# A change to a kernel

A Trainium2 kernel in raw Bass. Each change is traced through the code before it is run; then its result is given, and at the end why.

## The inputs

From the reference program:

~~~python
D_MODEL = 1024
BATCH = 1
SEQ = 256
DEPTH = 2
EPS = 1e-6
NEG_INF = -1e30
HEAD_DIM = 64
ATT_HEADS = 8
ATT_WIDTH = ATT_HEADS * HEAD_DIM
MOBA_BLOCK = 256
MOBA_TOPK = 3
MOBA_Q_CHUNK = 32
ROPE_THETA = 10000.0
CONV_WIDTH = 256
CONV_GROUPS = 4
CONV_KERNEL = 31
GLA_HEADS = 4
GLA_DK = 64
GLA_DV = 64
GLA_KWIDTH = GLA_HEADS * GLA_DK
GLA_VWIDTH = GLA_HEADS * GLA_DV
GLA_GATE_RANK = 16
GLA_TAU = 16.0
GLA_CHUNK = 64
MIX_WIDTH = ATT_WIDTH + CONV_WIDTH + GLA_VWIDTH
IN_WIDTH = 3 * ATT_WIDTH + 2 * CONV_WIDTH + 2 * GLA_KWIDTH + 2 * GLA_VWIDTH + GLA_GATE_RANK
D_FF = 2816
FFN_RES = 0.5
N_MOD = 9
DEPTH_2 = 4
N_MIXERS = 3
MEM_LEN = 256
DA_HEADS = 8
DA_QK_DIM = 64
DA_V_DIM = 2 * DA_QK_DIM
Q_BLOCK = 128
REL_BUCKETS = 32
REL_MAX_DIST = 128
HG_EXPAND = 128
HG_HEADS = D_MODEL // HG_EXPAND
HG_V_DIM = D_MODEL // HG_HEADS
HG_CHUNK = 64
SG_CHUNK = 128
SG_GROUPS = 8
SG_WIDTH = D_MODEL
SG_GROUP_DIM = SG_WIDTH // SG_GROUPS
CA_HEADS = 4
CA_HEAD_DIM = D_MODEL // CA_HEADS
def setup_inputs(seed=0):
    out = dict(first_inputs(seed))
    for name, value in second_inputs(seed + 1).items():
        if name != "x":
            out[name + "_2"] = value
    return out
def setup_inputs(seed=0):
    import zlib
    import numpy as np
    out = dict(_drawn_inputs(seed))
    spreads = {}
    factors = {'ffn1_norm': 2.807,
     'q_norm': 8.0,
     'k_norm': 8.0,
     'conv_b': 2.83,
     'conv_norm_g': 2.887,
     'conv_norm_b': 5.801,
     'gla_gate_b': 5.476,
     'gla_out_norm': 5.093,
     'ffn2_norm': 3.195,
     'norm_cross_2': 8.0,
     'norm_mem_2': 8.0,
     'norm_final_2': 2.819,
     'da_lk1_2': 3.573,
     'da_lk2_2': 6.297,
     'da_subln_2': 3.188,
     'hg_lower_bounds_2': 5.121,
     'hg_onorm_2': 6.033,
     'sg_vnorm_2': 8.0}
    for name, (base, spread) in spreads.items():
        noise = np.random.default_rng([zlib.crc32(name.encode()), seed]).standard_normal(out[name].shape)
        drawn = base * np.exp(spread * noise) if base else spread * noise
        out[name] = __import__('jax').numpy.asarray(drawn.astype(out[name].dtype))
    for name, factor in factors.items():
        out[name] = (out[name] * factor).astype(out[name].dtype)
    return out
~~~

## The kernel

This version passes the check below. Parts that the changes do not touch are left out, as marked.

~~~python
from contextlib import ExitStack
from itertools import chain, cycle
import numpy as np
import concourse.bass as bass
from concourse import mybir
F32 = mybir.dt.float32
F32R = mybir.dt.float32r
I32 = mybir.dt.int32
ALU = mybir.AluOpType
ACT = mybir.ActivationFunctionType
AX = mybir.AxisListType
P = 128
D = 1024
KT = D // P
S = 256
# ... lines 16 to 18 left out
DFF = 2816
STEPS = DFF // 256
# ... lines 21 to 28 left out
ADA_BUFS = 4
# ... lines 30 to 96 left out
class Stage:
    def __init__(self, kind, i=None, gain=None, ready=None, bank=None, mod=None, source=None, free=None,
                 pos=None, reads=None, modnorm=None, units=None, src=None, name=None, l=None, mixer=None,
                 uses=None, ada=None, last=None, gn=None, heads=None, masked=None, pairs=None, tree=None,
# ... lines 101 to 103 left out
        self.i, self.gain, self.ready, self.bank = i, gain, ready, bank
        self.mod, self.source, self.free, self.pos = mod, source, free, pos
        self.reads, self.modnorm, self.units, self.src = reads, modnorm, units, src
        self.name, self.l, self.mixer, self.uses = name, l, mixer, uses
        self.ada, self.last, self.gn, self.heads = ada, last, gn, heads
        self.masked, self.pairs, self.tree, self.rope = masked, pairs, tree, rope
        self.j, self.layer, self.n, self.h, self.early, self.late = j, layer, n, h, early, late
        self.add, self.defer, self.turn, self.then, self.out = add, defer, turn, then, out
# ... lines 112 to 118 left out
class Unit:
    def __init__(self, pos, slot, use, read, what, cols=256, token_major=False, bank=True, b=None):
        self.pos, self.slot, self.use, self.read, self.bank = pos, slot, use, read, bank
        self.what, self.cols, self.token_major = what, cols, token_major
        self.b = slot if b is None else b
class Plan:
# ... lines 125 to 130 left out
    def unit(self, src, size, what, cols=256, token_major=False, bank=True, b=None):
        s = self.slot
        b = s if b is None else b
        u = Unit(len(self.stream), s, self.uses[s], self.reads[b], what, cols, token_major, bank, b)
        self.stream.append((s, self.uses[s], src, size))
        self.uses[s] += 1
        self.reads[b] += bank
        self.slot = (s + 1) % SLOTS
        return u
    def columns(self, w, c0, n, what, token_major=False, cols=256, bank=True):
        view = w.rearrange("(k p) m -> p k m", p=P)
        return [self.unit(view[:, :, c0 + 256 * i:c0 + 256 * i + cols], KT * cols, (what, i), cols, token_major, bank)
                for i in range(n)]
    def column(self, w, c0, what, i, b, token_major=False, cols=256, bank=True):
        view = w.rearrange("(k p) m -> p k m", p=P)
        return self.unit(view[:, :, c0 + 256 * i:c0 + 256 * i + cols], KT * cols, (what, i), cols, token_major, bank, b)
    def banks_beside(self, keys):
        beside = sorted({0, 1, 2, 3} - {u.b for u in keys}, reverse=True)
        first = 1 - beside[1] if beside[1] < 2 else 0
        return chain(beside, cycle((first, 1 - first)))
    def ffn(self, w_in, w_out):
        s = self.slot
        a_view = w_in.rearrange("(k p) m -> p k m", p=P)
        st = Stage(kind="ffn", uses=list(self.uses), reads=list(self.reads), pos=len(self.stream))
        st.slots = [(s + i) % SLOTS for i in range(SLOTS)]
        def ab(j):
            for half in (0, 1):
                c0 = half * DFF + 256 * j
                self.unit(a_view[:, :, c0:c0 + 256], UNIT, None)
        def out(j):
            for t in (2 * j, 2 * j + 1):
                self.unit(w_out[P * t:P * (t + 1), :], D, None, bank=False)
        ab(0)
        self.slot = s
        for j in range(1, STEPS):
            ab(j)
            out(j - 1)
        out(STEPS - 1)
        return st
def build(nc, a, out):
    ctx = ExitStack()
    with ctx:
# ... lines 173 to 206 left out
        ps = ctx.enter_context(nc.psum_tensor("ps", [P, 8, 512], F32))
# ... lines 208 to 230 left out
        ada_acc, ada_raw = work(3584, 4, 256), work(4608, ADA_BUFS, KT, 256)
# ... lines 232 to 274 left out
        q = {n: sem(n) for n in (
            "const_in const_rest mem_in token_in rows_first rows_in misc_in line_out bias_out aux_in "
            "rows_turned misc_turned bias_mm vec_copied tok_turned tok_copied pro_v pro_s c_ready "
            "ada_sum ada_red ada_col "
# ... lines 279 to 286 left out
        ada_landed = [sem(f"ada_landed{i}") for i in range(ADA_BUFS)]
# ... lines 288 to 314 left out
        H_DONE = [LEAD - 1 + sum(H_FILL[:g]) // 2 for g in range(len(H_FILL) + 1)]
        plan = Plan()
        stages = plan.stages
        tally = dict.fromkeys("add defer norm modnorm ffn gn heads masked pairs tree rope project out diff".split(), 0)
# ... lines 319 to 322 left out
        def norm(name, i, ready, bank, mod=None, source=None):
            st = Stage(kind="norm", i=take("norm"), gain=(name, KT * i), ready=ready, bank=bank, mod=mod,
                       source=source, free=last_use[0], pos=len(plan.stream), reads=list(plan.reads),
                       modnorm=take("modnorm", mod is not None))
# ... lines 327 to 331 left out
            stages.append(Stage(kind="project", units=units, src=src, name=name, l=l, free=()))
            return units
        def out_project(w, mod=None, banks=None):
            units = [plan.column(w, 0, "out", n, banks[n] if banks else plan.slot) for n in range(4)]
            last_use[0] = units[-1]
            stages.append(Stage(kind="out", mixer=stages[-1], units=units, mod=mod, i=take("out")))
            return [(read[u.b], u.read + 1) for u in units]
        def ffn(w_in, w_out, mod=None, ada=None):
            st = plan.ffn(w_in, w_out)
            st.i, st.mod, st.ada = take("ffn"), mod, ada
            b = st.slots[1]
            last_use[0] = Unit(0, b, st.uses[b] + STEPS - 1, 0, None)
            stages.append(st)
            return [(q["x_new"], 4 * st.i + p + 1) for p in range(4)]
        stages.append(Stage(kind="prologue"))
        norm("norm_mem_2", 0, [(q["tok_copied"], p + 1) for p in range(4)], 2, source="mem")
        stages.append(Stage(kind="start"))
# ... lines 349 to 355 stand in the diff
                     for n, (name, c0, i, cols) in enumerate(MIX_ORDER)]
            last_use[0] = units[-1]
            stages.append(Stage(kind="mix1", l=l, units=units, last=units[-1], gn=take("gn", 5), heads=take("heads", 8),
                                masked=take("masked", 8), pairs=take("pairs", 4), rope=take("rope", 4),
                                reads=list(plan.reads)))
            mixed = stages[-1]
            ready = out_project(a["mix_w_out"][l], mod=(l, 1), banks=(1, 2, 0, 3))
            mixed.out = stages[-1]
            norm("ffn2_norm", l, ready, 4, mod=(l, 2))
            ready = ffn(a["ffn2_w_in"][l], a["ffn2_w_out"][l], mod=(l, 2), ada=(32, 10 * (2,)) if l == 0 else None)
        for i in range(DEPTH2):
            wkv = a["ca_w_kv_2"][i]
            pos = len(plan.stream)
            keys = plan.columns(wkv, 0, 2, "xk")
            st = norm("norm_mix_2", i, ready, 4)
            st.early, st.add, st.pos = True, take("add"), pos
            keys = project("cross", keys, src="mem")
# ... lines 373 to 412 left out
            ready = out_project(w_out)
            pos = len(plan.stream)
            kunits = plan.columns(wkv, 512, 2, "xk2")
            st = norm("norm_cross_2", i, ready, 4)
# ... lines 417 to 423 left out
            ready = out_project(a["ca_w_o_2"][i])
            out_stage = stages[-1]
            out_stage.then = norm("norm_ffn_2", i, ready, 4)
            out_stage.then.defer, out_stage.then.add = take("defer"), take("add")
            ready = ffn(a["ffn_w_gu_2"][i], a["ffn_w_down_2"][i])
            stages[-1].defer, stages[-1].late = out_stage.then.defer, out_stage.then
        norm("norm_final_2", 0, ready, 2, source="final")
        stages.append(Stage(kind="final"))
        current = None
        for st in stages:
            if st.kind == "norm" and st.source is None:
                current = st.i
            st.h = current
        scaled_norms = [st for st in stages if st.kind == "norm" and st.defer is None]
        for turn, st in enumerate(scaled_norms):
# ... lines 439 to 455 left out
                while at[0] < n_stream and at[0] <= pos + far:
                    s, use, _, size = plan.stream[at[0]]
                    if last.get(s, -1) >= max(pos, 0):
                        return
                    split(s, use, size)
                    last[s] = at[0]
                    at[0] += 1
            return ahead
        def tiles4(v, cols, keep=slice(None)):
            return v.rearrange("p (c t) -> p c t", t=cols)[:, keep, :]
        def gate_parts(j):
            return (ghi[:, :, :], glo[:, :, :]) if j < STEPS - 1 else (fhi[:, 0:2, :], flo[:, 0:2, :])
        def ffn_pos(st, j):
            base = st.pos + 2 + 4 * (j - 1)
            return (st.pos, st.pos + 1, None, None) if j == 0 else (base, base + 1, base + 2, base + 3)
        def Lane_conv_s(l, k):
# ... lines 472 to 480 stand in the diff
            m = st.mixer
            if m.kind == "mix1":
                if k >= 6:
                    return q["gla_lo"], m.l + 1
                return (q["values_lo"], m.pairs + k + 1) if k < 4 else (q["conv_lo"], m.l + 1)
            if m.kind == "hgrn":
                return q["tree_lo"], tree_base(m.tree) + k // 2 + 1
            if m.kind == "sgu":
                return q["sgu_lo"], k // 2 + 1
            return q["values_lo"], m.pairs + k // 2 + 1
        def out_bank(st, n):
            b = st.units[n].b
            if st.mixer.kind == "mix1":
                return 6 if n == 3 else b
            taken = {"diff": (2, 3), "cross": (3,)}.get(st.mixer.kind, ())
            return 5 if n == 0 and b in taken else b
# ... lines 497 to 525 left out
        def _(sp):
            sent = [0]
            def load(semaphore, dst, src):
                sp.dma_start(dst, src).then_inc(semaphore, 16)
            def stream(upto):
                while sent[0] < min(upto, n_stream):
                    s, use, src, size = plan.stream[sent[0]]
                    if use == 0:
                        sp.wait_ge(*((q["tok_turned"], 4), (q["tok_turned"], 8), (q["norm_t"], 8),
                                     (q["line_out"], 16))[s])
                    if use > 0:
                        sp.wait_ge(hi_done[s], use)
                    if use > 0:
                        sp.wait_ge(lo_done[s], use)
                    dst = raw[:, s, 0:size]
                    if size == D:
                        load(landed[s], dst, src)
                    else:
                        load(landed[s], dst.rearrange("p (k m) -> p k m", k=KT), src)
# ... lines 545 to 551 stand in the diff
                view = a["ada_w"][l].rearrange("(k p) m -> p k m", p=P)
                load(ada_landed[u % ADA_BUFS], ada_raw[:, u % ADA_BUFS], view[:, :, 256 * w:256 * (w + 1)])
            for st in stages:
                if st.kind == "prologue":
                    c = a["constants"]
                    load(q["const_in"], con[:, 0:N_FIRST], c[:, 0:N_FIRST])
                    for name in FIRST_ROWS:
                        load_row(load, q["rows_first"], name)
                    load(q["mem_in"], tok_mem, a["mem_2"].rearrange("o (t p) d -> p (o t) d", p=P))
                    for u in range(2):
                        ada(u)
                    for u in range(2, ADA_BUFS):
                        ada(u)
                    load(q["token_in"], tok_x, a["x"].rearrange("o (t p) d -> p (o t) d", p=P))
                    for u in range(4, 6):
                        ada(u)
                    stream(1)
                    for u in range(6, 8):
                        ada(u)
                    stream(2)
                    sp.wait_ge(*PRO.at(0, "line"))
                    load(q["line_out"], line, bias_line[0:8, :])
                elif st.kind == "ffn":
                    stream(st.pos + 2)
                    if st.ada:
                        u, per = st.ada
# ... lines 578 to 584 stand in the diff
                            u += per[j]
                            if (st.i, j) == (0, 6):
                                c = a["constants"]
                                load(q["const_rest"], con[:, N_FIRST:], c[:, N_FIRST:N_RESIDENT])
# ... lines 589 to 594 stand in the diff
                        sp.wait_ge(q["bias_out"], 16)
                        src = bass.AP(tensor=scratch.tensor, offset=scratch.offset + P - 1,
                                      ap=[[8 * 384 - 1, P], [384, 8], [1, S]])
                        load(q["aux_in"], d_bias, src)
                    if st.kind == "sgu":
                        sp.wait_ge(q["ffn_lo"], STEPS * 5 + 1)
                        load(q["aux_in"], s_w, a["sg_w_s_2"][0].rearrange("g t s -> t g s"))
                        load(q["aux_in"], s_bias, a["sg_b_s_2"][0].partition_broadcast(P))
                    if st.kind == "out" and st.mixer.kind == "mix1" and st.mixer.l == 0:
                        sp.wait_ge(q["line_out"], 16)
                        load(q["bias_out"], scratch.rearrange("r h c -> r (h c)"),
                             line.rearrange("(o h) c -> o (h c)", o=1).broadcast_to([P, 8 * 384]))
                    stream(st.units[-1].pos + 1)
                elif st.kind == "final":
                    o = out.rearrange("o (t p) d -> p (o t) d", p=P)
                    for t in range(ST):
                        sp.wait_ge(q["final_c"], 4 * (t + 1))
# ... lines 612 to 628 left out
        def _(act):
# ... lines 630 to 667 left out
            def norm(st):
# ... lines 669 to 672 left out
                for p in range(4):
                    act.wait_ge(*st.ready[p])
                    if st.defer is not None:
# ... lines 676 to 680 left out
                if st.early or st.defer is not None:
# ... lines 682 to 688 left out
                if st.source == "final" or st.defer is not None:
                    return
                if st.free and st.source is None:
                    act.wait_ge(used[st.free.slot], st.free.use + 1)
                hi = mhi if st.source == "mem" else hhi
                for k in range(KT):
                    act.wait_ge(q["norm_t"], 8 * st.turn + k + 1)
                    if st.mod is None:
                        f(hi[:, k, :], norm_x[:, k, :], ACT.Copy).then_inc(q["norm_hi"], 1)
                    else:
                        l, n = st.mod
# ... lines 700 to 703 left out
            def ffn(st):
                A, B, _, O1 = st.slots
                lo0 = STEPS * st.i
                for j in range(STEPS):
                    pa, pb, o0, o1 = ffn_pos(st, j)
                    ahead(pa)
                    if st.defer is not None:
                        act.wait_ge(read[A], st.reads[A] + j + 1)
                        f(silu_a, silu_a, ACT.Silu).then_inc(q["ffn_silu"], 1)
                    else:
                        act.wait_ge(used[A], st.uses[A] + j + 1)
                        if st.reads[B] + j > 0:
                            act.wait_ge(read[B], st.reads[B] + j)
                        f(silu_a, ps[:, A, :], ACT.Silu).then_inc(read[A], 1)
                    ahead(pb)
                    if j:
                        ahead(o1, AHEAD if j < STEPS - 1 else 2)
                    act.wait_ge(read[B], st.reads[B] + j + 1)
                    if j < STEPS - 1 and st.uses[O1] + j > 0:
                        act.wait_ge(used[O1], st.uses[O1] + j)
                    f(gate_parts(j)[0], product, ACT.Copy).then_inc(q["ffn_hi"], 1)
                    if (st.i, j) == (0, 8):
                        rope_tables()
                    if (st.i, j) == (3, 1):
                        f(lam[:, 8:12], lam[:, 4:8], ACT.Exp).then_inc(q["c_ready"], 1)
                    if (st.i, j) == (3, 5):
                        act.wait_ge(*PRO.at(0, "mx_d"))
                        f(lb[:, 8:12, :], lb[:, 4:8, :], ACT.Exp).then_inc(q["c_ready"], 1)
                ahead(ffn_pos(st, STEPS)[3] - 2, 2)
# ... lines 733 to 1030 left out
            run = dict(prologue=prologue, start=start, norm=norm, ffn=ffn, project=project, mix1=mix1, diff=diff,
# ... lines 1032 to 1035 left out
        def _(dve):
# ... lines 1037 to 1050 left out
            def first_columns(st):
# ... lines 1052 to 1054 left out
                ada_pair(0, 0)
# ... lines 1056 to 1073 left out
            def prologue(st):
                first_columns(st)
                ada_pair(2, 1)
# ... lines 1077 to 1122 left out
            def ada_pair(u, s=0):
                for c in range(2):
                    dve.wait_ge(ada_landed[(u + c) % ADA_BUFS], 16 * ((u + c) // ADA_BUFS + 1))
                if reduced[s]:
                    dve.wait_ge(q["ada_red"], reduced[s])
                reduced[s] = u + 2
                for k in range(KT):
                    for c in range(2):
                        w, acc = ada_raw[:, (u + c) % ADA_BUFS, k, :], ada_acc[:, 2 * s + c, :]
                        if k == 0:
                            m = ts(acc, w, silu_c[:, 0:1], None, ALU.mult)
                        else:
                            dve.wait_ge(q["ada_sum"], summed(u) + 2 * k + c - 1)
                            m = stt(acc, w, silu_c[:, k:k + 1], acc, ALU.mult, ALU.add)
                        m.then_inc(q["ada_sum"], 1)
            def ada_columns(u0, u1, batch, bank):
                dve.wait_ge(q["ada_red"], u1)
                for l in range(DEPTH1):
                    a0, a1 = max(2 * u0, 72 * l), min(2 * u1, 72 * (l + 1))
                    if a0 < a1:
                        m = tt(mods[:, a0:a1], ps[:, bank, a0:a1], col(f"ada_b{l}", a0 - 72 * l, a1 - a0), ALU.add)
                m.then_inc(q["ada_col"], 1)
                dve.wait_ge(q["ada_col"], batch)
            def start(st):
                ada_pair(6, 0)
                ahead(-1, 1)
                ada_columns(0, 8, 1, 3)
            def add_up(st):
                for p in range(1, 4 if st.add is not None else 1):
# ... lines 1152 to 1162 left out
            def norm(st):
                i = st.i
                if st.defer is not None:
# ... lines 1166 to 1173 left out
                if st.mod is not None:
                    l, n = st.mod
# ... lines 1176 to 1180 left out
                dve.wait_ge(q["norm_rs"], i + 1)
                hi, lo = (mhi, mlo) if st.source == "mem" else (hhi, hlo)
                def low(k):
                    shift = 0.0
                    if st.mod is not None:
                        c = 72 * l + 24 * n + k
                        shift = mods[:, c:c + 1]
                    dve.wait_ge(q["norm_hi"], 8 * i + k + 1)
                    stt(lo[:, k, :], norm_x[:, k, :], shift, hi[:, k, :].bitcast(F32), ALU.add, ALU.subtract)\
                        .then_inc(q["norm_lo"], 1)
                src = mem if st.source == "mem" else x
                for k in range(KT):
                    g = gain[:, k:k + 1] if st.mod is not None else col(name, at + k)
                    stt(norm_x[:, k, :], src[:, k, :], g, rstd[:, 1, :], ALU.mult, ALU.mult).then_inc(q["norm_t"], 1)
                    if k and st.source != "final":
                        low(k - 1)
# ... lines 1197 to 1202 stand in the diff
                lo0 = STEPS * st.i
                A, B, _, O1 = st.slots
                for j in range(STEPS):
                    pa, pb, o0, o1 = ffn_pos(st, j)
                    ahead(pb if st.defer is None else pa)
                    if st.defer is not None:
                        n = STEPS * st.defer + j
                        dve.wait_ge(used[A], st.uses[A] + j + 1)
                        if j == 0:
                            dve.wait_ge(q["norm_rs"], st.late.i + 1)
                        if st.reads[B] + j > 0:
                            dve.wait_ge(read[B], st.reads[B] + j)
                        root = rstd[:, 1:2, :].broadcast_to([P, 2, S])
                        tt(silu_a, rows2(ps[:, A, :]), root, ALU.mult).then_inc(read[A], 1)
                        ahead(pb)
                        dve.wait_ge(q["ffn_silu"], n + 1)
                        tt(silu_a, silu_a, root, ALU.mult).then_inc(q["ffn_sr"], 1)
                        dve.wait_ge(used[B], st.uses[B] + j + 1)
                        if lo0 + j > 0:
                            dve.wait_ge(q["ffn_lo"], lo0 + j)
                        dve.wait_ge(q["ffn_sr"], n + 1)
                        tt(product, rows2(ps[:, B, :]), silu_a, ALU.mult).then_inc(read[B], 1)
                        ahead(o1 if j else pb + 1, AHEAD if j < STEPS - 1 else 2)
                        dve.wait_ge(q["ffn_hi"], lo0 + j + 1)
                        dve.wait_ge(read[B], st.reads[B] + j + 1)
                        hi, lo = gate_parts(j)
                        tt(lo, product, hi.bitcast(F32), ALU.subtract).then_inc(q["ffn_lo"], 1)
                        continue
                    dve.wait_ge(read[A], st.reads[A] + j + 1)
                    dve.wait_ge(used[B], st.uses[B] + j + 1)
                    if lo0 + j > 0:
                        dve.wait_ge(q["ffn_lo"], lo0 + j)
                    tt(product, silu_a, rows2(ps[:, B, :]), ALU.mult).then_inc(read[B], 1)
                    ahead(o1 if j else pb + 1, AHEAD if j < STEPS - 1 else 2)
# ... lines 1237 to 1243 stand in the diff
                    if (st.i, j) == (0, 4):
                        turned_angle("sin", turned_sin, 0.0)
                    if (st.i, j) == (0, 6):
                        turned_angle("cos", turned_cos, 0.25)
                    if (st.i, j) == (3, 2):
                        lambdas()
                    if (st.i, j) == (3, 4):
                        bounds_spread()
                    if (st.i, j) == (3, 6):
                        lower_bounds()
# ... lines 1254 to 1260 stand in the diff
                    if 4 * st.i > 0:
                        dve.wait_ge(q["x_new"], 4 * st.i)
                    ts(scale_out[:, :], mods[:, c:c + 8], 0.5, None, ALU.mult).then_inc(q["ffn_scale"], 1)
                    dve.wait_ge(q["ffn_scale"], st.i + 1)
                for p in range(4):
                    if p < 3:
                        dve.wait_ge(q["ffn_out"], 3 * st.i + p + 1)
                    else:
                        dve.wait_ge(used[B], st.uses[B] + STEPS + 1)
                    if st.mod:
                        for t in range(2):
                            k = 2 * p + t
                            m = stt(x[:, k, :], ps[:, 4 + p, 256 * t:256 * t + 256], scale_out[:, k:k + 1], x[:, k, :],
                                    ALU.mult, ALU.add)
                    else:
                        m = tt(x[:, 2 * p:2 * p + 2, :], x[:, 2 * p:2 * p + 2, :], rows2(ps[:, 4 + p, :]), ALU.add)
                    m.then_inc(q["x_new"], 1)
                ahead(ffn_pos(st, STEPS)[3] - 2, 2)
            def outp(st):
                for n, u in enumerate(st.units):
# ... lines 1281 to 1284 left out
                    if st.mod:
                        l, k3 = st.mod
# ... lines 1287 to 1326 left out
            def up(tree, L, Q, K, F):
# ... lines 1328 to 1332 left out
                elif L > 1:
# ... lines 1334 to 1337 left out
                    first = fv[:, :, 0, 0:1].broadcast_to([P, n, m])
                    second = fv[:, :, 1, 0:1].broadcast_to([P, n, m])
                    tt(qv[:, :, 1, :], qv[:, :, 1, :], first, ALU.mult).then_inc(q["level_up"], 1)
# ... lines 1341 to 1743 left out
            run = dict(prologue=prologue, start=start, norm=norm, ffn=ffn, project=project, mix1=mix1, diff=diff,
# ... lines 1745 to 1748 left out
        def _(pe):
# ... lines 1750 to 1756 left out
            def product(dst, w, xh, xl, first, last):
                wh, wl = w
                mm(dst, wh, xh, start=first, stop=False)
# ... lines 1760 to 1775 left out
            def unit(u, src, h, extra=()):
                weights(u)
                if u.read > 0:
                    pe.wait_ge(read[u.b], u.read)
                for e in extra:
                    pe.wait_ge(*e)
                if src == "mem":
                    pe.wait_ge(q["norm_lo"], 8)
                xh, xl = h_parts(src)
                th, tl = tiles(u.slot, u.cols)
                if src == "h" and not u.token_major and u.cols == 2 * P:
                    both(u.b, th, tl, h).then_inc(used[u.slot], 1)
                    return
                for m in range(u.cols // P if not u.token_major else ST):
                    for k in range(KT):
                        if src == "h" and h is not None and m == 0:
                            pe.wait_ge(q["norm_lo"], 8 * h + k + 1)
                        c = slice(P * m, P * m + P)
                        dst = ps[:, u.b, 256 * m:256 * m + 256]
                        if u.token_major:
                            first, last = k == 0, k == KT - 1
                            mm(dst, xh[:, k, c], th[:, k, :], start=first, stop=False)
                            mm(dst, xh[:, k, c], tl[:, k, :], start=False, stop=False)
                            o = mm(dst, xl[:, k, c], th[:, k, :], start=False, stop=last)
# ... lines 1800 to 1807 stand in the diff
                        dst = ps[:, bank, at:at + 1] if isinstance(u, int) else ps[:, bank, bass.ds(at, 1)]
                        o = mm(dst, ada_acc[:, 2 * s + c, P * t:P * t + P], ones[:, 0:1], start=True, stop=True)
                o.then_inc(q["ada_red"], 2)
            def ada_direct(u, bank):
                pe.wait_ge(ada_landed[u % ADA_BUFS], 16 * (u // ADA_BUFS + 1))
                for t in range(2):
                    dst = ps[:, bank, 2 * u + t:2 * u + t + 1]
                    for k in range(KT):
                        o = mm(dst, ada_raw[:, u % ADA_BUFS, k, P * t:P * t + P], silu_c[:, k:k + 1], start=k == 0,
                               stop=k == KT - 1)
                o.then_inc(q["ada_red"], 1)
            def turn_tokens(n, tok):
                for p in range(4):
                    if n:
                        pe.wait_ge(q["tok_copied"], p + 1)
                    for kk in range(2):
                        for t in range(ST):
# ... lines 1825 to 1828 left out
            def prologue(st):
# ... lines 1830 to 1832 left out
                pe.wait_ge(q["mem_in"], 16)
                turn_tokens(0, tok_mem)
                n_rows = sum(2 if r in ("q_norm", "k_norm", "gla_out_norm") else 1 for r in ROWS) - len(FIRST_ROWS)
                pe.wait_ge(q["rows_in"], 16 * n_rows)
                pe.wait_ge(*PRO.at(0, "vec"))
                for t in range(1, 4):
                    o = turn(ps[:, 0, 128 * t:128 * t + VEC_COLS[t]], rows[0:VEC_COLS[t], t, :])
                o.then_inc(q["rows_turned"], 1)
                pe.wait_ge(q["misc_in"], 16 * 8)
                for n in range(4):
                    turn(ps[:, 1, 32 * n:32 * n + CONV_K], conv_rows[0:CONV_K, n // 2, P * (n % 2):P * (n % 2) + P])
                turn(ps[0:BUCKETS, 1, 128:136], bias_rows[0:8, :]).then_inc(q["misc_turned"], 1)
            def start(st):
                pe.wait_ge(*PRO.at(0, "cols"))
                mm(ps[0:8, 0, 0:384], bias_cols[0:BUCKETS + 1, :], bucket[0:BUCKETS + 1, :], start=True,
                   stop=True).then_inc(q["misc_turned"], 1)
                ada_pair(0, 0, 3)
# ... lines 1850 to 1856 stand in the diff
                    return
                if st.bank < SLOTS:
                    if st.reads[st.bank] > 0:
                        pe.wait_ge(read[st.bank], st.reads[st.bank])
                if st.add is not None:
                    pe.wait_ge(q["norm_add"], 3 * st.add + 3)
                    for k in range(2):
                        o = mm(ps[:, st.bank, 0:S], ones, norm_x[:, k, :], start=k == 0, stop=k == 1)
                for p in range(4 if st.add is None else 0):
                    pe.wait_ge(q["norm_sq"], 4 * st.i + p + 1)
                    for k in (2 * p, 2 * p + 1):
                        o = mm(ps[:, st.bank, 0:S], ones, norm_x[:, k, :], start=k == 0, stop=k == KT - 1)
# ... lines 1869 to 1874 stand in the diff
                lo0 = STEPS * st.i
                def weights_of(slot, n):
                    pe.wait_ge(hi_done[slot], U[slot] + n + 1)
                    pe.wait_ge(lo_done[slot], U[slot] + n + 1)
                def ab(slot, n, first=False):
                    weights_of(slot, n)
                    if not (isinstance(n, int) and R[slot] + n == 0):
                        pe.wait_ge(read[slot], R[slot] + n)
                    th, tl = tiles(slot)
                    hi, lo = (hhi, hlo) if st.defer is None else (fhi, flo)
                    if first:
                        both(slot, th, tl, st.h, (hi, lo)).then_inc(used[slot], 1)
                        return
                    for m in range(2):
                        for k in range(KT):
                            c = slice(P * m, P * m + P)
                            o = product(ps[:, slot, 256 * m:256 * m + 256], (th[:, k, c], tl[:, k, c]), hi[:, k, :],
                                        lo[:, k, :], k == 0, k == KT - 1)
                    o.then_inc(used[slot], 1)
                def outs(n, first=False):
                    pe.wait_ge(q["ffn_lo"], n + (lo0 + 1))
                    for t, slot in enumerate((O0, O1)):
                        weights_of(slot, n)
                        for m in range(KT):
                            w = (whi[:, slot, P * m:P * m + P], wlo[:, slot, P * m:P * m + P])
                            dst = ps[:, 4 + m // 2, 256 * (m % 2):256 * (m % 2) + 256]
                            for i, (a_, b_) in enumerate(((w[0], ghi), (w[0], glo), (w[1], ghi))):
                                o = mm(dst, a_, b_[:, t, :], start=first and t == 0 and i == 0 and m % 2 == 0,
                                       stop=False, skip_group_check=True)
                        o.then_inc(used[slot], 1)
                ab(A, 0, first=True)
                if st.defer is not None:
                    norm(st.late, True)
                ab(B, 0)
                def step(n, first=False):
                    ab(A, n + 1)
                    ab(B, n + 1)
                    outs(n, first)
                u0, per = st.ada or (0, 10 * (0,))
                for n in range(2):
                    step(n, n == 0)
                    for c in range(per[n] // 2):
                        ada_pair(u0 + sum(per[:n]) + 2 * c, c, O1)
# ... lines 1918 to 1924 stand in the diff
                    weights_of(slot, STEPS)
                for m in range(KT):
                    dst = ps[:, 4 + m // 2, 256 * (m % 2):256 * (m % 2) + 256]
                    for t, slot in enumerate((A, B)):
                        w = (whi[:, slot, P * m:P * m + P], wlo[:, slot, P * m:P * m + P])
                        for i, (a_, b_) in enumerate(((w[0], last_hi), (w[0], last_lo), (w[1], last_hi))):
                            o = mm(dst, a_, b_[:, t, :], start=False, stop=t == 1 and i == 2 and m % 2 == 1,
                                   skip_group_check=True)
                        if m == KT - 1:
# ... lines 1934 to 1939 stand in the diff
                    if n == 0 and st.late:
                        norm(st.late, True)
            def group_sum(g, bank, src, what):
                pe.wait_ge(q["gn_sq"], g + 1)
                mm(ps[:, bank, :], what, src, start=True, stop=True).then_inc(q["gn_ss"], 1)
            def level(tree, L, Q, K, heads, dst, part):
                base = UPS * tree
                if L:
                    pe.wait_ge(q["level_up"], base + (1 if L == 1 else 3 * L - 3))
                for h in range(heads):
                    rows_, tile = part(h)
                    d = dst(h, L)
                    if L == LEVELS - 1:
                        o = mm(d[:, 0:P], K[rows_, tile, 0:P], Q[rows_, tile, P:S], start=True, stop=True)
                        continue
                    for t in range(ST):
                        c = slice(P * t, P * t + P)
# ... lines 1957 to 1961 left out
            def mix1(st):
# ... lines 1963 to 2041 left out
                    mm(ps[:, 4, :], block, (conv_acc, conv_sq)[n], start=True, stop=True).then_inc(q["conv_mm"], 1)
                ORDER = (0, 1, 2, 3, 6, 7, 4, 5)
                def out(n, *ks):
                    u = outs[n]
                    if ks[0] == ORDER[0]:
                        weights(u)
                        if u.read > 0:
                            pe.wait_ge(read[u.b], u.read)
                    th, tl = tiles(u.slot)
                    bank = out_bank(st.out, n)
                    for k in ks:
                        pe.wait_ge(*mixer_tile(st.out, k))
                        for i, (w, x_) in enumerate(((th, fhi), (th, flo), (tl, fhi))):
                            for m in range(2):
                                o = mm(ps[:, bank, 256 * m:256 * m + 256], w[:, k, P * m:P * m + P], x_[:, k, :],
                                       start=k == ORDER[0] and i == 0 and m == 0,
                                       stop=k == ORDER[-1] and i == 2 and m == 1, skip_group_check=True)
# ... lines 2059 to 2065 stand in the diff
                half(us[4], "h", 0)
                head_sum(0)
                half(us[4], "h", 1)
                half(us[5], "h", 0)
                head_sum(1)
                rope(0)
                half(us[5], "h", 1)
                pe.wait_ge(q["gn_out"], st.gn + 1)
                half(us[6], "h", 0)
                head_sum(2)
                rope(1)
                half(us[6], "h", 1)
                pe.wait_ge(q["gn_out"], st.gn + 2)
                half(us[7], "h", 0)
                head_sum(3)
                rope(2)
                scores(0)
# ... lines 2083 to 2145 left out
            def half(u, src, m):
# ... lines 2147 to 2156 left out
                for k in range(KT):
                    first, last = k == 0, k == KT - 1
                    if u.token_major:
                        mm(dst, xh[:, k, c], th[:, k, :], start=first, stop=False)
                        mm(dst, xh[:, k, c], tl[:, k, :], start=False, stop=False)
                        o = mm(dst, xl[:, k, c], th[:, k, :], start=False, stop=last)
                    else:
                        o = product(dst, (th[:, k, c], tl[:, k, c]), xh[:, k, :], xl[:, k, :], first, last)
                if m == 1:
                    o.then_inc(used[u.slot], 1)
            def diff(st):
# ... lines 2168 to 2191 left out
                for u, src in us[:LEAD]:
                    unit(u, src, st.h)
# ... lines 2194 to 2212 left out
                unit(*us[LEAD + 10], st.h)
            def hgrn(st):
# ... lines 2215 to 2233 left out
                for u, src in us[:LEAD]:
                    unit(u, src, st.h)
# ... lines 2236 to 2267 left out
            def sgu(st):
# ... lines 2269 to 2286 left out
                for n, u in enumerate(us):
                    unit(u, "h" if n < 8 else "mem", st.h)
# ... lines 2289 to 2343 left out
            run = dict(prologue=prologue, start=start, norm=norm, ffn=ffn, project=project, mix1=mix1, diff=diff,
# ... lines 2345 to 2361 left out
~~~

## The check

Each version is built for the chip and then run in the instruction-level simulator with its race detector on. The run must end, and the outputs must be finite and agree with the reference within bounds. A version can fail by a data race, a semaphore race, a deadlock, NaN or inf, wrong values, a read of memory that it has not written, or a refusal by the build. The simulator fills memory that was never written with NaN and refuses most reads of bytes that still belong to an earlier tile.

## Change 1, to the kernel above

~~~diff
--- before.py
+++ after.py
@@ -349,7 +349,7 @@
         ready = [(q["tok_copied"], p + 5) for p in range(4)]
         for l in range(DEPTH1):
             norm("ffn1_norm", l, ready, 2, mod=(l, 0))
-            ready = ffn(a["ffn1_w_in"][l], a["ffn1_w_out"][l], mod=(l, 0), ada=((8, (4, 4) + 8 * (2,)), (52, 10 * (2,)))[l])
+            ready = ffn(a["ffn1_w_in"][l], a["ffn1_w_out"][l], mod=(l, 0), ada=((8, 11 * (2,)), (52, 10 * (2,)))[l])
             norm("mix_norm", l, ready, 2, mod=(l, 1))
             w = a["mix_w_in"][l]
             units = [plan.column(w, c0, name, i, n % 3, token_major=name in ("mv", "c_v"), cols=cols, bank=name not in ("mq", "mk"))
@@ -472,9 +472,9 @@
             return q["conv_s"], 4 * l + k
         def tree_base(n):
             return n
-        ADA_BY_PE = (4, 6)
-        def summed(u):
-            return 8 * (u if isinstance(u, int) and u <= ADA_BY_PE[0] else u - ADA_BY_PE[1] + ADA_BY_PE[0])
+        ADA_BY_PE = (4, 5, 30, 31)
+        def summed(u, first=None):
+            return 8 * (u - sum(w < (u if first is None else first) for w in ADA_BY_PE))
         SG_V = SG_T = 4
         MIX_F = (0, 20)
         def mixer_tile(st, k):
@@ -545,7 +545,7 @@
                     sent[0] += 1
             def ada(u):
                 l, w = divmod(u, ADA_UNITS)
-                if ADA_BUFS + ADA_BY_PE[0] <= u < ADA_BUFS + ADA_BY_PE[1]:
+                if u - ADA_BUFS in ADA_BY_PE:
                     sp.wait_ge(q["ada_red"], u - ADA_BUFS + 1)
                 elif u >= ADA_BUFS:
                     sp.wait_ge(q["ada_sum"], summed(2 * ((u - ADA_BUFS) // 2) + 2))
@@ -578,7 +578,7 @@
                         stream(st.pos + 2 + 4)
                         if st.i:
                             sp.wait_ge(q["norm_lo"], 8 * (st.h + 1))
-                        for j in range(STEPS - 1):
+                        for j in range(len(per)):
                             stream(st.pos + 2 + 4 * min(j + 1, STEPS - 1))
                             for n in range(per[j]):
                                 ada(u + n)
@@ -589,6 +589,9 @@
                                 sp.wait_ge(q["pro_s"], 1)
                                 load(q["const_rest"], gate_w[112:128, :, :], a["gla_gate_w"].rearrange("l r c -> r l c"))
                     stream(st.pos + 2 + 4 * (STEPS - 1) + 2)
+                    if st.i == 0:
+                        ada(30)
+                        ada(31)
                 elif st.kind in ("project", "mix1", "hgrn", "out", "diff", "sgu"):
                     if st.kind == "diff":
                         sp.wait_ge(q["ffn_lo"], STEPS * (3 + st.layer) + 1)
@@ -1197,6 +1200,8 @@
                 if st.source == "final":
                     return
                 low(KT - 1)
+                if st.mod == (0, 1):
+                    ada_columns(28, 32, 3, 1)
                 if i:
                     ahead(st.pos)
             def ffn(st):
@@ -1237,7 +1242,7 @@
                     dve.wait_ge(q["ffn_hi"], lo0 + j + 1)
                     hi, lo = gate_parts(j)
                     tt(lo, product, hi.bitcast(F32), ALU.subtract).then_inc(q["ffn_lo"], 1)
-                    if st.ada and j < STEPS - 1:
+                    if st.ada and j < len(st.ada[1]):
                         u0, per = st.ada
                         for n in range(per[j] // 2):
                             ada_pair(u0 + sum(per[:j]) + 2 * n, n)
@@ -1254,7 +1259,7 @@
                 ahead(ffn_pos(st, STEPS)[3] - 2, 1)
                 if st.ada:
                     u0, per = st.ada
-                    ada_columns(u0, u0 + sum(per), st.i + 2, O1)
+                    ada_columns(u0, u0 + sum(per[:STEPS - 1]), 2 if st.i == 0 else st.i + 3, O1)
                 if st.mod:
                     l, n = st.mod
                     c = 72 * l + 8 * (3 * n + 2)
@@ -1800,8 +1805,8 @@
                         else:
                             o = product(dst, (th[:, k, c], tl[:, k, c]), xh[:, k, :], xl[:, k, :], k == 0, k == KT - 1)
                 o.then_inc(used[u.slot], 1)
-            def ada_pair(u, s, bank):
-                pe.wait_ge(q["ada_sum"], summed(u + 2))
+            def ada_pair(u, s, bank, first=None):
+                pe.wait_ge(q["ada_sum"], summed(u + 2, first))
                 for c in range(2):
                     for t in range(2):
                         at = 2 * (u + c) + t
@@ -1850,7 +1855,7 @@
                 pe.wait_ge(q["token_in"], 16)
                 turn_tokens(1, tok_x)
                 ada_pair(2, 1, 3)
-                for u in range(*ADA_BY_PE):
+                for u in ADA_BY_PE[:2]:
                     ada_direct(u, 3)
             def norm(st, late=False):
                 if (st.early or st.defer is not None) and not late:
@@ -1869,6 +1874,9 @@
                 o.then_inc(q["norm_ss"], 1)
                 if st.i == 1:
                     ada_pair(6, 0, 3)
+                if st.mod == (0, 1):
+                    for u in ADA_BY_PE[2:]:
+                        ada_direct(u, 1)
             def ffn(st):
                 U, R = st.uses, st.reads
                 A, B, O0, O1 = st.slots
@@ -1918,7 +1926,7 @@
                 with pe.Fori(2, STEPS - 1) as n:
                     step(n)
                     if st.ada:
-                        ada_pair(u0 + per[0] + per[1] - 4 + 2 * n, 0, O1)
+                        ada_pair(u0 + per[0] + per[1] - 4 + 2 * n, 0, O1, u0)
                 pe.wait_ge(q["ffn_lo"], lo0 + STEPS)
                 last_hi, last_lo = gate_parts(STEPS - 1)
                 for slot in (A, B):
@@ -1934,6 +1942,8 @@
                             o.then_inc(used[slot], 1)
                     if m in (1, 3, 5):
                         o.then_inc(q["ffn_out"], 1)
+                if len(per) == STEPS:
+                    ada_pair(u0 + sum(per[:-1]), 0, B)
             def project(st):
                 for n, u in enumerate(st.units):
                     unit(u, st.src, st.h, st.free if n == 0 else ())
@@ -2059,7 +2069,7 @@
                     if ks[-1] == ORDER[-1]:
                         o.then_inc(used[u.slot], 1)
                 for n in range(3):
-                    unit(us[n], "h", st.h)
+                    unit(us[n], "h", st.h, ((q["ada_col"], 3),) if n == 1 and l == 0 else ())
                 half(us[3], "h", 0)
                 gates()
                 half(us[3], "h", 1)
~~~

### Trace

1. The diff, hunk by hunk.
- Line 352: the first FFN's `ada` becomes `(8, 11 * (2,))`, so units 8..29 instead of 8..31.
- `ADA_BY_PE` becomes (4, 5, 30, 31), and `summed` counts the skipped units, optionally as of `first`. This touches waits on `ada_sum`.
- SP `ada`: the refill of a PE-consumed buffer waits on `ada_red`, by membership.
- SP `ffn`: the loop runs over `len(per)`, and for `st.i == 0` units 30 and 31 are loaded at the end (`ada_raw` buffers 2 and 3).
- DVE `norm` for mod (0, 1): new `ada_columns(28, 32, 3, 1)`, which reads bank 1 and writes `mods` 56..63.
- DVE `ffn`: pairs also at j = 10. `ada_columns` covers the first ten pairs, with batches 2, 4 and 5.
- PE `ada_pair` gains `first`. `start` keeps units 4 and 5 direct. `norm` (0, 1) runs 30 and 31 direct into bank 1. `Fori` passes `u0`. The FFN tail runs the pair at 28 into bank B.
- PE `mix1`: unit 1 waits for `ada_col` >= 3 when l == 0.

2. Do the values of `summed` match the increments? DVE gives `m.then_inc(q["ada_sum"], 1)` sixteen times a pair.
- summed(2)=16, summed(4)=32, summed(6)=8*(6-2)=32, summed(8)=48. Pairs 0, 2 and 6 end at 16, 32 and 48.
- Pair 8 ends at summed(10)=64. Pair 28 starts at 208 and ends at summed(30)=224.
- summed(32)=8*(32-4)=224 and summed(34)=240.

The next pair after 28 is 32, and it starts at 224. The counts agree.

3. The register form in `Fori`: `u = u0 + per[0] + per[1] - 4 + 2 * n`, now u0 + 2n.
- u0 = 8: n=2 gives 12 and waits 8*(14-2)=96. Pairs 0, 2, 6, 8, 10 and 12 make 6*16=96. n=5 gives 18 and waits 144, nine pairs. n=9 gives 26 and waits 8*(28-2)=208.
- u0 = 32: four units lie below `first`. n=2 gives 36 and waits 8*(38-4)=272. After 224, pairs 32, 34 and 36 give 272.
- u0 = 52: n=9 gives 70 and waits 8*68=544. That is 72 units less 4, times 8.

For n = 0 and 1, c = 0 only, so PE and DVE both use s = 0. All agree.

4. `ada_red` counts: pairs add 2 and direct units 1, in unit order on PE: 2, 4, 5, 6, 8, then 10..28 in the first FFN, 30 from the tail pair, and 31 and 32 in `norm`. `ada(8)` waits 5, `ada(9)` waits 6, `ada(34)` waits 31 and `ada(35)` waits 32. Each is the PE read of the buffer being refilled. `ada_columns(8, 28, ...)` waits 28, and `ada_columns(28, 32, ...)` waits 32.

5. Are buffers refilled too early? `ada(28)` and `ada(29)` wait summed(26)=192, the end of pair 24. `ada(30)` and `ada(31)` wait summed(28)=208, the end of pair 26. `ada(32)` waits 224, the end of pair 28. Landed counts: 28 is buffer 0's eighth load, and DVE waits 16*(7+1)=128. Units 30 and 31 are the eighth loads of buffers 2 and 3, and `ada_direct` waits 128. The next load into buffer 2 is 34, behind `ada_red` 31, so no later increment can fill that count.

6. Can the accumulators be overwritten? All FFN pairs use s = 0. At j = 10, `reduced[0]` is 28 and DVE waits `ada_red` 28. PE reaches that in step 9 after `outs(9)`, which needs `ffn_lo` 10, given by DVE at j = 9. The tail pair raises 30, and pair 32 waits for 30. There is no overwrite.

7. Could SP, DVE and PE wait in a circle at j = 10? SP at j = 10 calls `stream(st.pos + 42)`, already sent at j = 9, then loads 28 and 29 behind pair 24 (j = 8). DVE needs those and `ada_red` 28. PE then waits `ffn_lo` 11, incremented before DVE's pair 28, and at the tail `ada_sum` 224. DVE's `ada_columns` needs only 28. Its p-loop needs `ffn_out` and `used[B]`, both incremented before PE's tail pair. SP's `stream(pos + 44)` needs the casts of positions 38 and 39, which `ahead` makes no later than j = 10. `ada(30)` follows. No circle closes.

8. Which bank is B? Nothing was streamed before the first FFN, so slots are (0, 1, 2, 3): B = 1, O1 = 3. The tail pair writes bank 1 columns 56..59. Is a reader of bank 1 still active? The last is DVE's `product` at j = 10, and PE has passed `pe.wait_ge(q["ffn_lo"], lo0 + STEPS)`, which DVE gives after it. DVE meanwhile reads bank 3 and banks 4..7. Moving the tail pair out of bank 3 avoids the bank collision named by the Trainium skill's page "PSUM — Partial Sum Buffer".

9. `ada_direct(30, 1)` and `(31, 1)` write columns 60..63. `start=k == 0` clears bits over the whole bank, but that page says only bits are cleared, not data. Columns 56..59 were each finished by one matmul with start and stop. Each column here runs its eight matmuls in sequence, so no partial sum is lost. The statistics sum goes to bank 2, so DVE or ACT reading it does not meet bank 1.

10. Who next writes bank 1? Mix units take `n % 3`: unit 0 bank 0, unit 1 bank 1. `unit` runs `for e in extra: pe.wait_ge(*e)` before its matmuls, so unit 1 starts after `ada_col` 3, the DVE read. Is this a circle? DVE's `ada_columns` stands after `low(KT - 1)` and needs only `ada_red` 32, which PE gives before `mix1`. Unit 0 needs `norm_lo`, already given. The assignment of `l` in PE's `mix1` is in left-out lines, so that is open.

11. Are the `mods` columns ready in time? `a0, a1` for (28, 32) are 56 and 64 for l = 0, empty for l = 1, so `m` is defined.
- The first FFN's gate uses 16..23, and norm and output (0, 1) use 24..47, both inside batches 1 and 2 (0..55).
- Norm (0, 2) uses shift 48..55 and the following eight, 56..63, which is batch 3, waited by DVE itself.
- The gate 64..71 is read after batch 4 (64..103).
- Layer 1's first norm begins at 72, also batch 4. Batch 5 covers 104..143.

`ada_col` runs start 1, FFN 2, norm 3, then `st.i + 3` = 4 and 5. No number is missed. Other waiters on `ada_col`, if any, are in left-out lines.

12. `ada_raw` and `ada_acc` are carved from `work`, and their life now extends into norm (0, 1). Does the norm's scratch overlap them? The passing kernel keeps `ada_acc` of pair 6 live through norm 1 until PE reads it after `norm_ss`, with loaded raw units waiting, so the norm's scratch lies apart. Mix scratch written after a mix unit's `used` is behind the direct matmuls, since the Trainium skill's page "TensorE: Matmul & The Clock Gate" says matmuls complete in program order. DVE is behind `ada_red` 32. An ACT write to `work` before its first wait on a mix unit cannot be checked, because those lines are left out.

13. Operands: `ada_direct` is the existing code with another bank and unit, and `ada_columns` has one PSUM input. Nothing new is illegal.

14. Weighing: every count, bank and buffer that is printed closes. The riskiest new access is the extended use of bank 1 for columns 56..63, closed by `((q["ada_col"], 3),) if n == 1 and l == 0` and the `ffn_lo` wait. What remains is in left-out lines: `l` in `mix1`, early ACT scratch and other `ada_col` waits. The forecast is a pass.

Verdict before the run: it passes the check (chance of passing: 85 in 100).

### Result

The version passed the check. It also gave the right result on a Trainium2 chip.

## Why change 1 passed

A near version failed with a data race:

~~~text
PsumBankConflict: PSUM bank conflict (core 0): DVE READ(ps) and the earlier PE WRITE(ps) both use PSUM bank 3, partitions 0-31, and nothing orders them: the earlier instruction is PE instruction #1730 and engine DVE is only synchronized with PE instructions through #1678.
Prior Instruction I-11792 :  PE Matmult out=[dt.float32@ps_set+1595:[[4096, 128], [1, 1]]] in=[dt.float32@con_set+128:[[1923, 128], [1, 1]], dt.float32@work_set+3968:[[12860, 128], [1, 128]]] start_tensor_calc=True stop_tensor_calc=True tile_size=(128, 128) tile_position=(0, 0)  update:S[ada_red]+=2
[cut]
~~~

From that version to this one:

~~~diff
--- before.py
+++ after.py
@@ -1202,5 +1202,5 @@
                 low(KT - 1)
                 if st.mod == (0, 1):
-                    ada_columns(28, 32, 3, 3)
+                    ada_columns(28, 32, 3, 1)
                 if i:
                     ahead(st.pos)
@@ -1877,5 +1877,5 @@
                 if st.mod == (0, 1):
                     for u in ADA_BY_PE[2:]:
-                        ada_direct(u, 3)
+                        ada_direct(u, 1)
             def ffn(st):
                 U, R = st.uses, st.reads
@@ -1944,5 +1944,5 @@
                         o.then_inc(q["ffn_out"], 1)
                 if len(per) == STEPS:
-                    ada_pair(u0 + sum(per[:-1]), 0, O1)
+                    ada_pair(u0 + sum(per[:-1]), 0, B)
             def project(st):
                 for n, u in enumerate(st.units):
@@ -2070,5 +2070,5 @@
                         o.then_inc(used[u.slot], 1)
                 for n in range(3):
-                    unit(us[n], "h", st.h)
+                    unit(us[n], "h", st.h, ((q["ada_col"], 3),) if n == 1 and l == 0 else ())
                 half(us[3], "h", 0)
                 gates()
~~~

The tightest place is the last modulation pair of the first FFN. PE issues `ada_pair(u0 + sum(per[:-1]), 0, B)` after its tail matmuls, while DVE runs `ada_columns(u0, u0 + sum(per[:STEPS - 1]), 2 if st.i == 0 else st.i + 3, O1)`. DVE waits only for `ada_red` 28; the tail pair raises it to 30. So nothing orders that read of bank 3 against the pair, and only the bank argument `B` (bank 1) separates them.

The near version passed `O1`. Its message names PE writing `ps_set+1595`: 1595 - 1536 = 59, column 59 of bank 3, the last column of unit 29, with `S[ada_red]+=2`. That identifies the tail pair. The DVE read is named only by its engine, but the counts single it out. The pair's 4 matmuls and the tail's 48 lead from #1730 back to #1678, so DVE had passed `ada_red` 28 and not yet `ffn_out`, which is where the batch 2 `ada_columns` stands. Different columns do not help: the PSUM skill page makes the hazard one of bank and quadrant, and the message agrees.

Bank 1 is free there. PE has passed `pe.wait_ge(q["ffn_lo"], lo0 + STEPS)`, which follows DVE's last product read. The direct units 30 and 31 and the batch 3 read use bank 1 too, and mix unit 1 waits with `((q["ada_col"], 3),)` before overwriting it.

The trace in hindsight. The forecast was right. Step 8 decided it, naming the bank 3 read beside the tail pair in bank 1; step 10 closed the next reuse of that bank. The recount agrees: `ada_sum` 208 before pair 28 and 224 after it, `ada_red` 28, 30, 31, 32, and `mods` 56..63 for batch 3. Step 12 inferred from the passing kernel that the norm's scratch lies apart from `ada_raw`, and left early ACT scratch open; both rest on left-out lines. Steps 10 and 11 left open the binding of `l` in `mix1` and other `ada_col` waiters. The checker's pass settles these for this build, and the chip run gave the right result.

To carry over. When a PE write is moved past the semaphore count that a DVE read of the same PSUM bank waits for, compare banks rather than columns. If it goes to another bank, check that bank's last reader before it and its next writer after it.
